# A change to a kernel

A Trainium2 kernel in raw Bass. Each change is traced through the code before it is run; then its result is given, and at the end why.

## The inputs

From the reference program:

~~~python
D_MODEL = 1024
BATCH = 1
SEQ = 512
DEPTH = 1
GRID_W = 64
PLE_DIM = 256
ATT_HEADS = 8
ATT_KV_HEADS = 2
HEAD_DIM = 128
Q_BLOCK = 128
ROPE_THETA = 10000.0
DN_HEADS = 8
DN_DK = 128
DN_DV = 128
CONV_K = 5
CHUNK = 64
EPS = 1e-6
ATT_W = ATT_HEADS * HEAD_DIM
KV_W = ATT_KV_HEADS * HEAD_DIM
DN_KW = DN_HEADS * DN_DK
DN_VW = DN_HEADS * DN_DV
IN_SIZES = (ATT_W, KV_W, KV_W, ATT_W,
            DN_KW, DN_KW, DN_VW, 2 * DN_HEADS, 2 * DN_HEADS, DN_VW,
            D_MODEL, D_MODEL)
IN_W = ATT_W + 2 * KV_W + ATT_W + 2 * DN_KW + DN_VW + 4 * DN_HEADS + DN_VW + 2 * D_MODEL
CTX_LEN = 256
GLA_HEADS = 4
GLA_DK = 64
GLA_DV = 128
GLA_WIDTH = GLA_HEADS * GLA_DV
GATE_RANK = 16
GATE_NORMALIZER = 16.0
POOL_WINDOWS = (2, 4, 8, 16)
POOL_GROUP = 128
POOL_WIDTH = POOL_GROUP * len(POOL_WINDOWS)
MIX_WIDTH = GLA_WIDTH + POOL_WIDTH
Q_COLS = GLA_HEADS * GLA_DK
K_COLS = GLA_HEADS * GLA_DK
V_COLS = GLA_WIDTH
G_COLS = GLA_WIDTH
A_COLS = 2 * GATE_RANK
OFF_K = Q_COLS
def setup_inputs(seed=0):
    out = dict(first_inputs(seed))
    for name, value in second_inputs(seed + 1).items():
        if name != "x":
            out[name + "_2"] = value
    return out
def setup_inputs(seed=0):
    import zlib
    import numpy as np
    out = dict(_drawn_inputs(seed))
    spreads = {}
    factors = {'q_norm': 7.639,
     'k_norm': 8.0,
     'ple_norm': 3.0,
     'norm1_g_2': 3.633,
     'b_decay_2': 3.991,
     'gla_norm_g_2': 23.201,
     'pool_scale_2': 15.747,
     'dn_norm': 5.037,
     'norm_post': 3.817,
     'norm2_g_2': 8.0}
    for name, (base, spread) in spreads.items():
        noise = np.random.default_rng([zlib.crc32(name.encode()), seed]).standard_normal(out[name].shape)
        drawn = base * np.exp(spread * noise) if base else spread * noise
        out[name] = __import__('jax').numpy.asarray(drawn.astype(out[name].dtype))
    for name, factor in factors.items():
        out[name] = (out[name] * factor).astype(out[name].dtype)
    return out
~~~

## The kernel

This version passes the check below. Parts that the changes do not touch are left out, as marked.

~~~python
import itertools
from contextlib import ExitStack
import numpy as np
import concourse.bass as bass
# ... lines 5 to 10 stand in the diff
P = 128
SEQ, DM = 512, 1024
NT = SEQ // P
KC = DM // P
EPS = 1e-6
HD = 128
# ... lines 17 to 21 left out
CTX = 256
NTC = CTX // P
CH2 = 64
H2, DK2, DV2 = 4, 64, 128
RANK = 16
GATE_NORM = 16.0
# ... lines 28 to 38 left out
CK = 64
NCK = SEQ // CK
C_ID, C_ONE, C_EPS = 0, 128, 256
C_SEL = C_EPS + 4
C_HEAD = C_SEL + 32
C_TA, C_TB, C_SAME = C_HEAD, C_HEAD + P, C_HEAD + 2 * P
# ... lines 45 to 52 stand in the diff
C_PAIR = C_REV + EPG
C_N = C_PAIR + 4
V_PRE, V_DN, V_N1, V_N2, V_GLA, V_PS, V_BADA, V_C, V_CC = 0, 8, 9, 17, 25, 26, 30, 78, 86
V_N = 94
def shape_constants():
    i = np.arange(P)
    p, f = i[:, None], i[None, :]
    c = np.zeros((P, C_N), np.float32)
    c[:, C_ID:C_ID + P] = p == f
    c[:, C_ONE:C_ONE + P] = 1.0
    same = p // CH2 == f // CH2
    up = p < CK
    c[:, C_TA:C_TA + P] = same & np.where(up, p <= f, p >= f)
    c[:, C_TB:C_TB + P] = same & np.where(up, p >= f, p <= f)
    c[:, C_SAME:C_SAME + P] = same
    fc = np.arange(CK)[None, :]
# ... lines 69 to 78 stand in the diff
    c[:, C_IOTA:C_IOTA + CAP] = np.arange(CAP)
    c[:, C_EPS + 3] = np.where(i < P - 1, NOWHERE, 2 * SEQ)
    c[:, C_TOK:C_TOK + 2 * NT] = p + P * (np.arange(2 * NT) // 2) + SEQ * (np.arange(2 * NT) % 2) - NOWHERE
    c[:, C_LT:C_LT + P] = p < f
    c[:, C_REV:C_REV + EPG] = EPG - np.arange(EPG)
    c[:, C_SEL:C_SEL + 32] = p % 32 == np.arange(32)[None, :]
    pair = np.arange(4)[None, :]
    c[:, C_PAIR:C_PAIR + 4] = (p // 64 == pair // 2) & (p % 32 == pair % 2)
    nf = HD // 4
    inv = (np.float32(ROPE_THETA) ** (-np.arange(nf, dtype=np.float32) / np.float32(nf))).astype(np.float32)
    t = np.arange(SEQ)
    ang = np.concatenate([(t // GRID_W).astype(np.float32)[:, None] * inv,
                          (t % GRID_W).astype(np.float32)[:, None] * inv], axis=1)
    rope = np.stack([np.cos(ang), np.sin(ang)], axis=1).astype(np.float32)
    rope = np.ascontiguousarray(rope.reshape(NT, P, 2, HD // 2).transpose(1, 0, 2, 3))
    def mean(n, w):
        m = np.zeros((n, n))
# ... lines 96 to 101 left out
    pool = np.zeros((len(WINDOWS), SEQ, SEQ))
    for g, w in enumerate(WINDOWS):
        pool[g] = (np.kron(mean(SEQ // GRID_W, w), mean(GRID_W, w)) - np.eye(SEQ)).T
    pool = pool.astype(np.float32).reshape(len(WINDOWS), NT, P, SEQ).transpose(2, 0, 1, 3)
    return c, rope, np.ascontiguousarray(pool)
def weight_order():
    blocks, slot_group = [], []
    def stream(key, name, col, n):
        blocks.append((key, name, col, n))
# ... lines 111 to 144 left out
    for key, col in ((("kv2", 0), O2_K), (("kv2", 1), O2_V), (("vp2", 0), O2_V + WC), (("vp2", 1), O2_P),
                     (("g2", 0), O2_G), (("g2", 1), O2_G + WC), (("qp2", 0), O2_Q), (("qp2", 1), O2_P + WC)):
# ... lines 147 to 152 left out
def laid_out(inputs):
# ... lines 154 to 167 left out
    kept = set(a) - {name for name, _, _ in wide} - {"p", "norm_pre", "dn_norm", "norm1_g_2", "norm2_g_2",
# ... lines 169 to 172 left out
class Lane:
    def __init__(self, eng, chain):
        self.eng, self.chain = eng, chain
        self.raised, self.followed = {}, {}
        self.i, self.per, self.at = None, {}, None
    def value(self, table, sem):
        n = table[sem]
        if self.i is None or not self.per.get((id(table), sem), 0):
            return n
        return self.i * self.per[(id(table), sem)] + n
    def did(self, ins, sem=None, also=()):
        sem = self.chain if sem is None else sem
        ins.then_inc(sem, 1)
        self.raised[sem] = self.raised.get(sem, 0) + 1
        self.eng.wait_ge(sem, self.value(self.raised, sem))
        for s in also:
            self.raise_(s)
    def go(self, ins, sem=None):
        sem = self.chain if sem is None else sem
        ins.then_inc(sem, 1)
        self.raised[sem] = self.raised.get(sem, 0) + 1
    def raise_(self, sem, n=1):
        self.raised[sem] = self.raised.get(sem, 0) + n
        self.eng.sem_inc(sem, n)
    def need(self, sem, n=1):
        self.followed[sem] = self.followed.get(sem, 0) + n
        self.eng.wait_ge(sem, self.value(self.followed, sem))
    def enter(self, i, raised, followed):
        self.i = i
        self.per = {}
        for s, n in raised.items():
            self.raised.setdefault(s, 0)
            self.per[(id(self.raised), s)] = n
# ... lines 206 to 208 left out
        self.at = (dict(self.raised), dict(self.followed))
    def done(self):
        self.i, self.per = None, {}
    def leave(self, turns):
        for table, before in ((self.raised, self.at[0]), (self.followed, self.at[1])):
            for s in table:
                per = self.per.get((id(table), s), 0)
                assert table[s] - before.get(s, 0) == per, (s, table[s] - before.get(s, 0), per)
                table[s] = before.get(s, 0) + turns * per
        self.i, self.per = None, {}
def build(nc, a, out, dumps):
    ctx = ExitStack()
    with ctx:
        def sb(name, *shape):
            return ctx.enter_context(nc.sbuf_tensor(name, [P, *shape], F32))
        def sem(name):
            return ctx.enter_context(nc.semaphore(name))
        const = sb("const", C_N)
        ident = const[:, C_ID:C_ID + P]
        ones = const[:, C_ONE:C_ONE + P]
        tri = [const[:, C_TA:C_TA + P], const[:, C_TB:C_TB + P]]
# ... lines 230 to 237 stand in the diff
        spare = const[:, C_EPS + 3:C_EPS + 4]
        fold = const[:, C_SEL:C_SEL + 32]
        fold_pair = const[:, C_PAIR:C_PAIR + 4]
        wslot01 = sb("wslot01", 2, KC * WC)
# ... lines 242 to 264 left out
        top = [0]
        def at(off, *shape):
            n = int(np.prod(shape))
            assert off + n <= ARENA, (off, n)
            top[0] = off + n
            v = arena[:, off:off + n]
            if len(shape) == 1:
                return v
            names = "abcde"[:len(shape)]
            return v.rearrange(f"p ({' '.join(names)}) -> p {' '.join(names)}",
                               **{k: s for k, s in zip(names[1:], shape[1:])})
# ... lines 276 to 294 left out
        top[0] = B + 76 * K
# ... lines 296 to 326 left out
        top[0] = D + 16 * K
# ... lines 328 to 367 left out
        hcT = at(16 * K, KC, CTX)
        ctxt = at(B + 56 * K, NTC, DM)
# ... lines 370 to 377 left out
        g2T = at(B + 8 * K, H2, SEQ)
        catT = at(B + 16 * K, KC, SEQ)
        k2 = at(B + 48 * K, NT + NTC, 256)
        v2 = at(top[0], NT + NTC, 512)
        p2 = at(top[0], NT, 512)
        a2T = at(top[0], SEQ + CTX)
# ... lines 384 to 387 left out
        la = at(top[0], NT + NTC, 512)
        G = top[0]
        pm = at(G, 2, NT, SEQ)
        top[0] = G + 2048
        kst_at = top[0]
        kst = at(top[0], NT + NTC, 512)
        sq4 = at(top[0], H2, SEQ)
# ... lines 395 to 401 stand in the diff
        sprev = at(16 * K, 2, 2, 8, P)
        wo23 = [extra[:, 0:KC * WC].rearrange("p (c n) -> p c n", n=WC), at(24 * K, KC, WC)]
        scm01, scm23 = at(G, 4, SEQ), at(B + 66 * K, 4, SEQ)
        scm = [scm01[:, n] for n in range(4)] + [scm23[:, n] for n in range(4)]
# ... lines 406 to 465 left out
        top[0] = Y + KC * 2 * DE
        wout = [wout01[:, 0], wout01[:, 1], at(top[0], 2, DM), at(top[0], 2, DM)]
        assert top[0] <= after_ygat
        top[0] = after_ygat
# ... lines 470 to 473 left out
        dummy = const[:, 0:DM]
        wout_early = {(RING, 0, 0): gtrow[:, :], (RING, 0, 1): const[:, C_HEAD:C_HEAD + DM],
# ... lines 476 to 499 left out
        psv = ctx.enter_context(nc.psum_tensor("psv", [P, 4, 512], F32))
        pss = ctx.enter_context(nc.psum_tensor("pss", [P, 4, 512], F32))
        names = """chain_v chain_s chain_p phase full_v free_v full_s free_s ld_const ld_vecs ld_rope
            ld_res ld_p ld_ctx ld_small ld_rowf ld_wrt ld_wo silu_z xn_ready hT_ready
            rs_in rs_out atok_ready rope_ready qkT_ready negmax_ready probs_ready probsn_ready pT_ready
            oT_ready oz_ready kT_ready ga_ready ga_step gg_ready gG_ready conv_ready silu_ready
# ... lines 506 to 512 stand in the diff
        s = {n: sem(n) for n in names}
        for n in """mix_kept kk_ready bx_ready be_ready bn_ready bsub_ready rhs_ready ex_ready e_ready cc_ready z_ready
                tte_ready tt_ready vb_ready r_ready vn_ready kdec_ready st_ready o_ready at_pre at_ready sum_ready qs_ready tap_ready rk_in rk_out bt_ready
# ... lines 516 to 529 left out
        for key, name, col, n in blocks:
            if n == 32:
                weights.append((key, a["w_db"].rearrange("p (c n) -> p c n", n=n), KC, n))
                continue
# ... lines 534 to 537 left out
        slot_of, before, turn_of, last = [], [], [], {}
        for end, many in slot_group:
            start = len(slot_of)
            for n in range(start, end):
                own = sum(weights[i][0] == "plep" for i in range(start, n))
                k = 4 if weights[n][0] == "plep" else (n - start - own) % many
                slot_of.append(k)
                before.append(last.get(k, (-1, 0))[0])
                turn_of.append(last.get(k, (-1, 0))[1] + 1)
# ... lines 547 to 629 left out
        def corner_c(v, u, j, n):
            o, c = {U_KV: ((k2, 0), (v2, 0)), U_VP: ((v2, WC), (p2, 0)), U_QP: ((q2tok, 0), (p2, WC))}[u][j]
# ... lines 632 to 634 left out
        def intra_job(n, hg):
            return V_CONV + 27 + 10 * n + (6 if n < NCK - 1 else 0) + hg
        def step_of(n):
            return (0, n) if n < NCK // 2 else (1, NCK - 1 - n)
        def chunk(q, x):
            c = NCK - 1 - q if x else q
            return slice(c * CK, (c + 1) * CK)
        HX = [slice(0, CK), slice(CK, P)]
        def off_block(g, x):
            lower = x == g
            i, j = (32, 0) if lower else (0, 32)
            return slice(x * CK + i, x * CK + i + 32), slice(x * CK + j, x * CK + j + 32), j, i
# ... lines 647 to 654 left out
        def over(v, m):
            return v.unsqueeze(1).broadcast_to([P, m, v.shape[1]])
        def by4(v):
            return v.rearrange("p (h n) -> p h n", h=4)
        S_DECAY = 191
        S_NORM = 225
        def reach(g, t):
            above = WINDOWS[g] // 2
# ... lines 663 to 683 stand in the diff
                b = inv_b[HX[x], g, :]
                rows_ = b.unsqueeze(2).broadcast_to([CK, 32, 32]) if x == g else b.unsqueeze(1).broadcast_to([CK, 32, 32])
                L.did(V.tensor_tensor(o, o, rows_, ALU.mult))
        def ones_of(L, V, g):
# ... lines 688 to 699 left out
        def await_stage(eng, n):
            eng.wait_ge(s["phase"], 3 * n)
            for r, many in stage_products[n].items():
                eng.wait_ge(s["full_" + r], many)
        block = ctx.enter_context(nc.Block())
        @block.tensor
        def _(pe):
# ... lines 707 to 711 left out
            def bank(r):
                n = jobs[r]
                if n >= 4:
                    pe.wait_ge(s["free_" + r], n - 3)
                jobs[r] += 1
                return banks[r][:, n % 4, :]
            def slot(key):
                n = at_slot[0]
                assert weights[n][0] == key, (weights[n][0], key)
# ... lines 721 to 745 left out
            def seven(u, x, part, term, first=False, by_token=False, lower=lambda: None, w=None):
# ... lines 747 to 755 left out
                def half(o, l, r, new, sig):
                    if by_token:
                        l, r = r, l
                    for j in range(2):
                        for c in range(4):
                            m = mm(o[:, j * HALF_T:(j + 1) * HALF_T], l[:, c, j * P:(j + 1) * P], r[:, c, :],
                                   start=new and j == 0 and c == 0, stop=j == 1 and c == 3,
                                   skip_group_check=True)
# ... lines 764 to 917 left out
            def key_query(n):
                g, q = step_of(n)
                o = bank("v")
                for h in range(NH):
                    for x in range(2):
                        ck = chunk(q, x)
# ... lines 924 to 984 left out
            for j in range(24 + 2):
# ... lines 986 to 1018 left out
                if j in KK_AT:
                    pe.wait_ge(s["silu_ready"], NH)
                    for q in KK_AT[j]:
                        o = bank("s")
                        for h in range(NH):
                            for x in range(2):
                                ck = chunk(q, x)
# ... lines 1026 to 1032 left out
            for n in range(NCK):
                more = n + 1 < NCK
                if n:
                    for hg in range(2):
                        pe.wait_ge(s["st_ready"], 4 * (n - 1) + 2 * hg + 2)
# ... lines 1038 to 1087 left out
            for t in range(NTC):
# ... lines 1089 to 1091 left out
            L.need(s["hc_ready"], NTC)
            L.need(s["half_ready"], NTC)
            wk, wv = slot(("kv2", 0)), slot(("kv2", 1))
            for t in range(NTC):
                token_tile("s", wk, t, hcT)
            for t in range(NTC):
                token_tile("s", wv, t, hcT)
            wv1 = slot(("vp2", 0))
            for t in range(NTC):
# ... lines 1101 to 1110 left out
            for src, n in ((h2T, SEQ), (hcT, CTX)):
# ... lines 1112 to 1120 left out
            assert jobs["s"] == S_DECAY, jobs["s"]
            for t in range(NT + NTC):
                mm(bank("s"), a2T[:, t * P:(t + 1) * P], wdec, start=True, stop=True).then_inc(s["full_s"], 1)
            seven(U_QP, h2T, part_c, term_c, by_token=True)
# ... lines 1125 to 1139 stand in the diff
                pe.wait_ge(s["ld_pm", g % 2], 16 * (g // 2 + 1))
                o = bank("v")
                for k in range(NT):
                    lo, hi = reach(g, k)
                    m = mm(o[:, lo:hi], p2[:, k, g * P:(g + 1) * P], pms[g][:, k, lo:hi], start=k == 0,
                           stop=k == NT - 1, skip_group_check=True)
# ... lines 1146 to 1150 left out
            L.need(s["la_ready"], NT + NTC)
# ... lines 1152 to 1169 left out
            def gate_row(c0):
                o = bank("s")
                for c in range(4):
                    m = mm(o[:, c * P:(c + 1) * P], mod[:, 16 + c0 + c, 0:1].broadcast_to([P, P]), ident,
# ... lines 1174 to 1203 stand in the diff
                    for t in range(NT):
                        tk = slice(t * P, (t + 1) * P)
                        m = [mm(o[hh][:, tk], kb[HX[hh], d, m2, tk], qb[HX[hh], d, m2, tk], start=True, stop=True)
# ... lines 1207 to 1227 stand in the diff
            wo2 = [slot(("wo2", 0)), slot(("wo2", 1))] + wo23
            pe.wait_ge(s["ld_wo"], 32)
            def logits(t):
                o = bank("v")
                L.need(s["h3_ready"])
# ... lines 1233 to 1238 left out
            def turn_x3(t):
                L.need(s["x3_raw"])
                turn_features(x3[:, t, :])
            L.need(s["sq2_ready"], H2)
            o = bank("s")
            for h in range(H2):
# ... lines 1245 to 1248 left out
            for b in range(4):
                for c in range(4, KC):
                    mm(first[b][:, 0:WC], catT[:, c, 0:P], wo2[b][:, c, :], start=(c == 4), stop=False)
                if b == 1:
                    L.need(s["o2_ready"])
                    assert jobs["s"] == S_NORM, jobs["s"]
                    for h in range(H2):
                        hq = slice(h * 32, (h + 1) * 32)
                        mm(bank("s"), fold[hq, 0:1].broadcast_to([32, P]), rr[hq, :], start=True, stop=True)\
                            .then_inc(s["full_s"], 1)
            L.need(s["cat_ready"], 4)
            for c in range(2):
                L.need(s["cat_ready"])
                for b in range(4):
                    mm(first[b][:, 0:WC], catT[:, c, 0:P], wo2[b][:, c, :], start=False, stop=False)
            L.need(s["cat_ready"], 2)
# ... lines 1265 to 1346 left out
            with pe.Fori(0, rounds) as r:
                round_v, round_s = [0], [0]
                def vbank():
                    n = v0 + round_v[0]
                    round_v[0] += 1
                    pe.wait_ge(s["free_v"], r * (4 * NP) + (n - 3))
                    return psv[:, n % 4, :]
                def sbank():
                    n = s0 + round_s[0]
                    round_s[0] += 1
                    pe.wait_ge(s["free_s"], r * (2 * NP) + (n - 3))
# ... lines 1358 to 1414 left out
            for t in MASKED:
# ... lines 1416 to 1419 left out
                if t in FOLDED:
                    for n, rows_ in enumerate((x3[:, t, :], ygat[:, 0, t, :], ygat[:, 1, t, :])):
                        if n:
                            pe.wait_ge(s["x3_raw"], NT + n)
# ... lines 1424 to 1429 left out
        def _(sp):
# ... lines 1431 to 1433 left out
            def stream_to(key):
                while True:
                    n = issued[0]
                    k, src, _, _ = weights[n]
                    if before[n] >= 0:
                        r, many = products_by["block", before[n]]
                        sp.wait_ge(s["full_" + r], many)
# ... lines 1441 to 1459 left out
            def save(t):
                sp.wait_ge(s["x3_ready"], t + 1)
                sp.dma_start(xn_dram[t * P:(t + 1) * P, :], x3n[:, t, :]).then_inc(s["ld_tile", t], 16)
                sp.dma_start(x3_dram[t * P:(t + 1) * P, :], x3[:, t, :]).then_inc(s["ld_tile", t], 16)
            def third_pair(t):
                sp.wait_ge(s["ld_tile", t], 48)
                sp.wait_ge(s["half_ready"], 2 * NT + NTC + t + 1)
# ... lines 1467 to 1540 left out
            r, many = products_by["block", len(weights) - 1]
            sp.wait_ge(s["full_" + r], many)
# ... lines 1543 to 1611 left out
        def _(act):
# ... lines 1613 to 1641 left out
            def turned(dst, t, gains, shifts):
                b = full()
                for c in range(4, KC):
                    o, src = dst[:, c, t * P:(t + 1) * P], b[:, (c - 4) * P:(c - 3) * P]
                    g = gains[:, c:c + 1]
                    if shifts is None:
                        ins = A(o, src, ACT.Copy, scale=g)
                    else:
                        ins = A(o, src, ACT.Identity, scale=g, bias=shifts[:, c:c + 1])
# ... lines 1651 to 1654 left out
            act.dma_start(const[:, 0:C_HEAD], a["c_masks"][:, 0:C_HEAD]).then_inc(s["ld_const"], 16)
# ... lines 1656 to 1680 left out
            def other_of(u, n, dst, func, sig=None, corner=corner):
                j, half = ((1, 1), (0, 1), (1, 0))[n]
# ... lines 1683 to 1688 left out
            def head_squares(u, j, n, sig):
                for tile in range(2 * n, 2 * n + 2):
                    for h in range(2 * (SEVEN[u][1] + j), 2 * (SEVEN[u][1] + j) + 2):
                        ins = A(jA[:, (2 * (tile % 2) + h % 2) * HD:(2 * (tile % 2) + h % 2 + 1) * HD], atok[:, tile, h * HD:(h + 1) * HD],
# ... lines 1693 to 1777 left out
            def off_second(n):
# ... lines 1779 to 1781 left out
                for x in range(2):
                    _, jb, _, ic = off_block(g, x)
                    L.did(A(dTT[jb, n % 2, :, ic:ic + 32], b[jb, 0:256].rearrange("p (h n) -> p h n", h=NH), ACT.Copy,
                            scale=-1.0), s["tt_ready"] if x else None, [s["free_s"]] if x else [])
# ... lines 1786 to 1825 left out
            for n in range(NCK):
                more = n + 1 < NCK
                g, q = step_of(n)
                for hg in range(2):
                    if 0 < n:
                        act.wait_ge(s["st_ready"], 4 * (n - 1) + 2 * hg + 2)
# ... lines 1832 to 1835 left out
                if n:
                    for hg in range(2):
# ... lines 1838 to 1840 left out
                        for h in range(hg * 4, hg * 4 + 4):
                            o = dQS[:, h, :] if g else oacc[:, q, h, :]
                            ins = A(o, b[:, (h % 4) * HD:(h % 4 + 1) * HD], ACT.Copy, scale=coef(co_eG, g, q, h))
# ... lines 1844 to 1856 left out
            act.wait_ge(s["vb_ready"], 2 * NCK)
# ... lines 1858 to 1918 left out
            L.did(A(ss[:, 32:32 + NT], ss[:, 32:32 + NT], ACT.Sqrt, bias=eps, scale=1.0 / DM), s["rs_out"])
            for n in range(2, 2 * NTC):
# ... lines 1921 to 1925 left out
            corner_of(U_KV, None, ACT.Copy, corner_c)
# ... lines 1927 to 1931 left out
            corner_of(U_VP, None, ACT.Copy, corner_c)
# ... lines 1933 to 1937 left out
            for t in range(NT + NTC):
                L.need(s["absz_ready"])
                L.did(A(zabs[t], zabs[t], ACT.Exp, scale=-1.0))
            L.need(s["full_s"], NT + NTC)
            seen[0] += NT + NTC
            hold_third(U_QP, held_d)
            for t in range(NT + NTC):
                L.did(A(zabs[t], zabs[t], ACT.Ln, bias=one), s["lz_ready"])
            corner_of(U_QP, None, ACT.Copy, corner_c)
            L.did(A(ss[:, 60:61], eps, ACT.Exp))
            act.sem_inc(s["phase"])
            for n in range(4):
                d, m2 = divmod(n, 2)
                if n == 2:
                    act.wait_ge(s["la_ready"], 4)
                    for j in range(2):
                        evict(q2T[:, j, :], SEQ, "k2_ready", ACT.Copy, scale=DK2 ** -0.5)
# ... lines 1955 to 1967 stand in the diff
            for g in range(4):
                b = full()
                L.did(A(catT[:, 4 + g, :], b, ACT.Copy, scale=cols[:, V_PS + g:V_PS + g + 1]), s["cat_ready"], [s["free_s"]])
# ... lines 1971 to 1976 stand in the diff
                L.did(A(sq4[:, h, :], b, ACT.Square), s["sq2_ready"])
                L.did(A(catT[:, h, :], b, ACT.Copy), s["rt2_ready"], [s["free_s"]])
            evict(rr, SEQ, "rt2_ready", ACT.Sqrt, bias=eps, scale=1.0 / DV2)
            L.need(s["full_s"], H2)
            seen[0] += H2
# ... lines 1982 to 1988 left out
            L.need(s["lg_ready"])
            L.did(A(lexp, lexp, ACT.Exp), s["lexp_ready"])
# ... lines 1991 to 1993 left out
            L.did(A(row_f[:, NP:], b[:, NP:ROUNDS * NP], ACT.Copy), s["lexp_ready"], [s["free_s"]])
# ... lines 1995 to 1999 left out
            def hid_turned(k, job):
                L.need(s["full_s"])
                L.did(A(hidT[:, k, :, :], pss[:, (q0 + job) % 4, 0:2 * P].rearrange("p (c n) -> p c n", c=2),
                        ACT.Copy), None, [s["hidT_ready"], s["free_s"]])
            raised = {s["sil_ready"]: NP, s["hidT_ready"]: NP, s["free_s"]: NP, s["chain_s"]: 2 * NP, s["mask_kept"]: 1}
            followed = {s["full_s"]: 2 * NP, s["sil_used"]: NP, s["mask_turned"]: 1}
            rounds = rounds_of(act)
            with act.Fori(0, rounds) as r:
                L.enter(r, raised, followed)
# ... lines 2009 to 2022 left out
            def root_of(n):
# ... lines 2024 to 2027 left out
                else:
                    act.wait_ge(s["x3_ready"], NT + n + 1 - sum(u in FOLDED for u in END[:n]))
# ... lines 2030 to 2033 left out
            for t in FOLDED:
                act.wait_ge(s["ld_tile", t], 96)
                for k in range(2):
                    ins = A(ygat[:, k, t, :], ygat[:, k, t, :], ACT.Copy, scale=ewt[:, t, k:k + 1])
# ... lines 2038 to 2041 left out
        def _(pool):
            L = Lane(pool, s["chain_p"])
            TT = nc.gpsimd.tensor_tensor
# ... lines 2045 to 2078 left out
            def keys(n, hg):
                g, q = step_of(n)
                if n:
                    pool.wait_ge(s["st_ready"], 4 * (n - 1) + 2 * hg + 2)
# ... lines 2083 to 2198 left out
            last_part(U_KV, part_c)
            nc.gpsimd.memset(wdec, 0.0).then_inc(s["zeroed"], 1)
            for u in range(U_VP, U_QP + 1):
# ... lines 2202 to 2207 stand in the diff
                    bounds_check=SEQ, oob_is_err=False).then_inc(s[f"xg_k{k}"], 16)
            def scatter(k, rows_):
                nc.gpsimd.indirect_dma_start(
                    y_dram, bass.IndirectOffsetOnAxis(ycol[:, k:k + 1], 0), rows_, None,
                    bounds_check=2 * SEQ, oob_is_err=False).then_inc(s[f"st_y{k}"], 16)
            def list_rows(col, k, rows_):
                nc.gpsimd.tensor_copy(col[:, k:k + 1], rows_).then_inc(s["icol_ready"], 1)
# ... lines 2215 to 2231 left out
            later = slice(NP, ROUNDS * NP)
# ... lines 2233 to 2235 left out
            L.did(TT(row_k[:, later], row_k[:, later], row_f[:, later], ALU.add))
# ... lines 2237 to 2239 left out
            L.did(TT(last_in, last_in, ewt, ALU.mult))
            L.did(TT(last_wt, pick[:, :, :, NE - 2:NE], last_in.unsqueeze(3).broadcast_to([P, NT, 2, 2]), ALU.mult))
# ... lines 2242 to 2267 left out
        def _(dve):
# ... lines 2269 to 2284 left out
            def mul(o, x, y, *sig):
                L.did(V.tensor_tensor(o, x, y, ALU.mult), *sig)
            def add(o, x, y, *sig):
                L.did(V.tensor_tensor(o, x, y, ALU.add), *sig)
            def scale(o, x, c, *sig):
# ... lines 2290 to 2412 left out
            dve.wait_ge(s["free_v"], L.raised[s["free_v"]])
# ... lines 2414 to 2533 left out
            def right_side(n, hg, b, also):
                g, q = step_of(n)
                dve.wait_ge(s["vb_ready"], 2 * n + hg + 1)
                for h in range(hg * 4, hg * 4 + 4):
                    ins = V.scalar_tensor_tensor(dVB[:, h, :], b[:, (h % 4) * HD:(h % 4 + 1) * HD],
# ... lines 2539 to 2543 left out
            for n in range(NCK):
# ... lines 2545 to 2560 left out
                if more:
                    for hg in range(2):
                        for x in range(2):
# ... lines 2564 to 2566 left out
                                L.did(V.tensor_copy(state[:, d, hg * 4:hg * 4 + 4, :], by4(b)), s["st_ready"],
                                      [s["free_v"]])
                                continue
                            for h in range(hg * 4, hg * 4 + 4):
                                v = state[:, d, h, :]
                                ins = V.scalar_tensor_tensor(v, v, coef(co[:, 6 + x, :], g, q, h),
# ... lines 2573 to 2726 left out
            dve.wait_ge(s["half_ready"], 2 * NT + NTC)
# ... lines 2728 to 2733 left out
            for c0, n in ((0, SEQ), (SEQ, CTX)):
                b = full()
                L.did(V.tensor_copy(a2T[:, c0:c0 + n], b[:, 0:n]), s["a2_ready"], [s["free_v"]])
# ... lines 2737 to 2741 left out
            for t in range(NT + NTC):
                dve.wait_ge(s["full_s"], S_DECAY + t + 1)
                add(la[:, t, :], pss[:, (S_DECAY + t) % 4, :], bdec, None, [s["free_s"]])
            for t in range(NT + NTC):
                z = la[:, t, :]
                L.did(V.scalar_tensor_tensor(zabs[t], z, -1.0, z, ALU.mult, ALU.max), s["absz_ready"])
            add_second(U_QP, held_d)
            for t in range(NT + NTC):
                L.need(s["lz_ready"])
                z = la[:, t, :]
# ... lines 2752 to 2754 left out
            def decayed(n):
                d, m2 = divmod(n, 2)
                L.need(s["bexp_ready"], 2)
                mul(qb[:, d, m2, :], q2T[:, m2, :], eb[:, n % 2, :])
                mul(kb[:, d, m2, :], k2T[:, m2, :], enb[:, n % 2, :], s["qb_ready"])
            def pooled(g):
                L.did(V.tensor_copy(pmTs[:, g, :], full()), s["mT_ready"], [s["free_v"]])
            def state_keys(t):
# ... lines 2763 to 2768 stand in the diff
            decayed(1)
            decayed(2)
            decayed(3)
            pooled(1)
            for t in STATES[0:4]:
                state_keys(t)
            pooled(2)
            for t in STATES[4:6]:
# ... lines 2777 to 2802 stand in the diff
                L.did(V.scalar_tensor_tensor(o, o, cols[:, V_GLA:V_GLA + 1], g2T[:, h, :], ALU.mult, ALU.mult))
            L.need(s["rt2_ready"])
            L.did(V.reciprocal(rr, rr), s["o2_ready"])
            for h in range(H2):
                dve.wait_ge(s["full_s"], S_NORM + H2)
                mul(catT[:, h, :], catT[:, h, :], pss[:, (S_NORM + h) % 4, :], s["cat_ready"], [s["free_s"]])
# ... lines 2809 to 2811 left out
            def turned_x3(t):
                turned(h3T, t, gain[:, 16:24], None, "h3_ready")
            def logits(t):
                b = full()
                L.did(V.scalar_tensor_tensor(lg[:, t, :], b[:, 0:NG + NE], ss[:, t:t + 1], lshift, ALU.mult, ALU.add),
                      s["free_v"])
# ... lines 2818 to 2820 left out
            for t in range(NT):
                for b2 in range(4):
                    if t and b2 == 2:
                        turned_x3(t - 1)
                    cs = slice(b2 * WC, (b2 + 1) * WC)
                    b = full()
                    mul(tmp, b[:, 0:WC], gtrow[:, cs], s["free_v"])
                    add(x1[:, t, cs], x1[:, t, cs], tmp, s["x3_raw"] if b2 == 3 else None)
# ... lines 2829 to 2832 left out
                if t < NT - 1:
                    norm(t)
                    scale(x3n[:, t, :], x3[:, t, :], ss[:, t:t + 1], s["x3_ready"])
            turned_x3(NT - 1)
            norm(NT - 1)
            scale(x3n[:, NT - 1, :], x3[:, NT - 1, :], ss[:, NT - 1:NT], s["x3_ready"])
# ... lines 2839 to 2862 left out
            L.did(V.tensor_tensor(lexp[:, :, NG], e2, e1, ALU.subtract), s["lg_ready"])
# ... lines 2864 to 2886 left out
            L.did(V.tensor_reduce(tmax[:, 2:3], b[:, NT * NE:(NT + 1) * NE], AXX, ALU.max), s["free_v"])
# ... lines 2888 to 2913 left out
            def to_xe(b, k, h):
                o = xe[:, k, h * 4:h * 4 + 4, :]
                for c in range(4):
                    ins = V.tensor_scalar(o[:, c, :], b[:, c * P:(c + 1) * P], gsp[:, 0, h * 4 + c:h * 4 + c + 1],
# ... lines 2918 to 2931 left out
            raised = {s["hid_ready"]: NP, s["free_v"]: 4 * NP, s["free_s"]: NP, s["sil_used"]: NP, s["xe_ready"]: 2 * NP,
# ... lines 2933 to 3003 left out
~~~

## The check

Each version is built for the chip and then run in the instruction-level simulator with its race detector on. The run must end, and the outputs must be finite and agree with the reference within bounds. A version can fail by a data race, a semaphore race, a deadlock, NaN or inf, wrong values, a read of memory that it has not written, or a refusal by the build. The simulator fills memory that was never written with NaN and refuses most reads of bytes that still belong to an earlier tile. The race detector takes semaphore waits and drains, with what follows from them, as order. Queue order serves between TensorE's matmuls and transposes, except in the row-tile case below; on another engine it does not order a compute instruction's write after an earlier compute instruction's read, whatever the distance. It also counts as data races, when nothing orders them, two engines on one PSUM bank and 32-partition quadrant, reads included; two matmuls from different row tiles of one tiling mode into one bank and quadrant; and two Pool instructions in which different Q7 cores both read or both write the same 16 partitions, the cores being counted from each operand's start partition. A wait on an engine's compute instruction covers its earlier compute instructions. Most reads of SBUF or PSUM bytes last written under another tensor's name are refused, padding included.

## Change 1, to the kernel above

~~~diff
--- before.py
+++ after.py
@@ -5,6 +5,7 @@
 from concourse import mybir
 F32 = mybir.dt.float32
 U32 = mybir.dt.uint32
+I32 = mybir.dt.int32
 ALU = mybir.AluOpType
 ACT = mybir.ActivationFunctionType
 AXX = mybir.AxisListType.X
@@ -45,8 +46,10 @@
 C_TC = C_HEAD + 3 * P
 C_DG = C_TC + 2 * CK
 C_BLE = C_DG + CK
-C_BGE, C_BGT, C_BLT = C_BLE + P, C_BLE + 2 * P, C_BLE + 3 * P
-C_IOTA = C_BLE + 4 * P
+C_BGE, C_BGT = C_BLE + P, C_BLE + 2 * P
+C_SUMS = C_BLE + 3 * P
+GSUM = P + 2
+C_IOTA = C_SUMS + 2 * GSUM
 C_TOK = C_IOTA + CAP
 C_LT = C_TOK + 2 * NT
 C_REV = C_LT + P
@@ -69,10 +72,14 @@
     c[:, C_TC:C_TC + CK] = np.where(up, p % CK <= fc, p % CK >= fc)
     c[:, C_TC + CK:C_TC + 2 * CK] = np.where(up, p % CK >= fc, p % CK <= fc)
     c[:, C_DG:C_DG + CK] = (p % CK) // 32 == fc // 32
-    c[:, C_BLE:C_BLE + P] = same & (p <= f)
-    c[:, C_BGE:C_BGE + P] = same & (p >= f)
-    c[:, C_BGT:C_BGT + P] = same & (p > f)
-    c[:, C_BLT:C_BLT + P] = same & (p < f)
+    c[:, C_BLE:C_BLE + P] = p <= f
+    c[:, C_BGE:C_BGE + P] = p >= f
+    c[:, C_BGT:C_BGT + P] = p > f
+    for d, (sums, half) in enumerate(((p <= f, p < CH2), (p >= f, p >= CH2))):
+        o = C_SUMS + d * GSUM
+        c[:, o:o + P] = sums.astype(np.float32) - half
+        c[:, o + P:o + P + 1] = 1.0
+        c[:, o + P + 1:o + P + 2] = half
     c[:, C_EPS] = EPS
     c[:, C_EPS + 1] = HD * EPS
     c[:, C_EPS + 2] = 1.0
@@ -230,8 +237,9 @@
         same = const[:, C_SAME:C_SAME + P]
         tri64 = [const[:, C_TC + g * CK:C_TC + (g + 1) * CK] for g in range(2)]
         diag32 = const[:, C_DG:C_DG + CK]
-        blk = [const[:, C_BLE:C_BLE + P], const[:, C_BGE:C_BGE + P]]
-        blk_rest = [const[:, C_BGT:C_BGT + P], const[:, C_BLT:C_BLT + P]]
+        kept = [const[:, C_BLE:C_BLE + P].bitcast(I32), const[:, C_BGE:C_BGE + P].bitcast(I32)]
+        sums_of = [const[:, C_SUMS + d * GSUM:C_SUMS + (d + 1) * GSUM] for d in range(2)]
+        rest_of = [const[:, C_BGT:C_BGT + P], const[:, C_LT:C_LT + P]]
         eps = const[:, C_EPS:C_EPS + 1]
         eps128 = const[:, C_EPS + 1:C_EPS + 2]
         one = const[:, C_EPS + 2:C_EPS + 3]
@@ -395,7 +403,7 @@
         top[0] -= H2 * SEQ
         eb = at(top[0], 2, SEQ)
         enb = at(top[0], 2, SEQ)
-        dec2 = at(top[0], 2, 2, 12)
+        dec2 = at(top[0], 2, 2, NT + NTC, 2)
         swork = at(top[0], 2, 2, 2, P)
         qb = at(0, 2, 2, SEQ)
         kb = at(8 * K, 2, 2, SEQ)
@@ -506,7 +514,7 @@
             half_ready row_ready sq_ready on_ready dz_ready mixT_ready sums_ready
             x1_ready x1T_ready x2_ready mod_ready h2_ready hc_ready mT_ready
             k2_ready a2_ready absz_ready lz_ready la_ready bexp_ready qb_ready kexp_ready kst_ready
-            sprev_ready sc_ready o2_ready sq2_ready rt2_ready cat_ready x3_raw x3_ready h3_ready lg_ready
+            sprev_ready sc_ready scm_ready o2_ready sq2_ready rt2_ready cat_ready x3_raw x3_ready h3_ready lg_ready
             lexp_ready ld_out half_win win_used wout_used ld_gs yb_ready hidT_ready sil_ready hid_ready out_ready picked_ready icol_ready rows_saved first_ready
             table_ready index_ready xg_k0 xg_k1 xe_ready st_y0 st_y1
             turns_ready sil_used zeroed dbp_ready mask_turned mask_kept last_ready""".split()
@@ -663,21 +671,16 @@
             below = WINDOWS[g] - 1 - above
             r = P // GRID_W
             return max(0, r * t - below) * GRID_W, min(SEQ // GRID_W, r * t + r + above) * GRID_W
-        def chunk_at(d, n):
-            c = n if n < 4 else n - 4
-            if d:
-                c = (3 if n < 4 else 7) - c
-            return (NT if n < 4 else 0) + c // 2, c % 2
-        def chunk_col(d, n):
-            t, u = chunk_at(d, n)
-            return 2 * t + u
+        def tile_at(d, n):
+            if n < NTC:
+                return NT + (NTC - 1 - n if d else n)
+            return NT + NTC - 1 - n if d else n - NTC
         def state_at(d, m2, n):
-            if n < 4:
+            if n < NTC:
                 return swork[:, n % 2, d, m2, :]
-            if n == 12:
-                return None
-            t, u = chunk_at(d, n)
-            return sprev[:, d, m2, 2 * t + u, :]
+            return sprev[:, d, m2, tile_at(d, n), :]
+        LAST_STATE = NT + NTC - 1
+        DELTA_STATES = 4 * (NCK - 1)
         def scale_rows(eng, L, V, g):
             for x in range(2):
                 o = inv_N[HX[x], g, :, :]
@@ -1125,15 +1128,18 @@
             def decay_sums(n):
                 d, m2 = divmod(n, 2)
                 col = d * 256 + m2 * P
-                for t0, many in ((0, NT), (NT, NTC)):
-                    o = bank("s")
-                    for t in range(many):
-                        m = mm(o[:, t * P:(t + 1) * P], la[:, t0 + t, col:col + P], blk[d], start=True, stop=True)
+                for tiles in (range(NT - 1), range(NT - 1, NT + NTC)):
+                    o, at_ = bank("s"), 0
+                    for t in tiles:
+                        r = sums_of[d] if t < NT else sums_of[d][:, P:]
+                        n_ = GSUM if t < NT else 2
+                        m = mm(o[:, at_:at_ + n_], la[:, t, col:col + P], r, start=True, stop=True)
+                        at_ += n_
                     m.then_inc(s["full_s"], 1)
             def decay_rests(t):
                 o = bank("s")
                 for d in range(2):
-                    m = mm(o[:, d * 256:(d + 1) * 256], blk_rest[d], la[:, t, d * 256:(d + 1) * 256],
+                    m = mm(o[:, d * 256:(d + 1) * 256], rest_of[d], la[:, t, d * 256:(d + 1) * 256],
                            start=True, stop=True)
                 m.then_inc(s["full_s"], 1)
             def pool(g):
@@ -1174,30 +1180,29 @@
                            start=True, stop=True)
                 m.then_inc(s["full_s"], 1)
             L.need(s["k2_ready"])
-            for n in range(12):
-                if n in (0, 4, 6):
+            for n in range(LAST_STATE):
+                if n in (0, 2, 3):
                     L.need(s["kst_ready"], 2)
-                for g in {0: (0, 1), 1: (2,), 2: (3,)}.get(n, ()):
+                for g in {0: (0, 1), 1: (2, 3)}.get(n, ()):
                     pool_out(g)
-                if n in (3, 5):
-                    gate_row(0 if n == 3 else 4)
-                if n == 9:
+                if n in (2, 3):
+                    gate_row(0 if n == 2 else 4)
+                if n == 4:
                     pe.wait_ge(s["ld_wrt"], 32)
                     o = bank("s")
                     product(o[:, 0:NG + NE], [(mod[:, 24 + c, 0:1].broadcast_to([P, P]), wrt[:, c, :])
                                               for c in range(KC)]).then_inc(s["full_s"], 1)
                 for d in range(2):
-                    t, u = chunk_at(d, n)
+                    t = tile_at(d, n)
                     o = bank("v")
-                    tok = slice(u * CH2, (u + 1) * CH2)
                     for m2 in range(2):
                         for hh in range(2):
                             h = 2 * m2 + hh
-                            m = mm(o[HX[hh], m2 * P:(m2 + 1) * P], kst[tok, t, d * 256 + h * 64:d * 256 + (h + 1) * 64],
-                                   v2[tok, t, h * P:(h + 1) * P], start=True, stop=True)
+                            m = mm(o[HX[hh], m2 * P:(m2 + 1) * P], kst[:, t, d * 256 + h * 64:d * 256 + (h + 1) * 64],
+                                   v2[:, t, h * P:(h + 1) * P], start=True, stop=True)
                     m.then_inc(s["full_v"], 1)
-                if n % 2 == 0 and n < 2 * H2:
-                    m2, d = divmod(n // 2, 2)
+                if n < 2 * 2:
+                    m2, d = divmod(n, 2)
                     if n == 0:
                         L.need(s["qb_ready"], 4)
                     o = [bank("v"), bank("v")]
@@ -1207,21 +1212,22 @@
                              for hh in range(2)]
                     for hh in range(2):
                         m[hh].then_inc(s["full_v"], 1)
-            L.need(s["sc_ready"], 2 * H2)
-            L.need(s["sprev_ready"])
             for m2 in range(2):
+                L.need(s["scm_ready"], 2)
                 o = [bank("s"), bank("s")]
+                for hh in range(2):
+                    h = 2 * m2 + hh
+                    for t in range(NT):
+                        tk = slice(t * P, (t + 1) * P)
+                        mm(o[hh][:, tk], v2[:, t, h * P:(h + 1) * P], scm[2 * h][:, tk],
+                           start=t == 0, stop=False, skip_group_check=True)
+                if m2 == 0:
+                    L.need(s["sprev_ready"], 2 * 2 * NT)
                 for d in range(2):
-                    for hh in range(2):
-                        h = 2 * m2 + hh
-                        for t in range(NT):
-                            tk = slice(t * P, (t + 1) * P)
-                            mm(o[hh][:, tk], v2[:, t, h * P:(h + 1) * P], scm[2 * h + d][:, tk],
-                               start=(d == 0 and t == 0), stop=False, skip_group_check=True)
-                    for c in range(8):
-                        ck = slice(c * CH2, (c + 1) * CH2)
-                        m = [mm(o[hh][:, ck], sprev[HX[hh], d, m2, c, :], qb[HX[hh], d, m2, ck], start=False,
-                                stop=(d == 1 and c == 7), skip_group_check=True) for hh in range(2)]
+                    for t in range(NT):
+                        tk = slice(t * P, (t + 1) * P)
+                        m = [mm(o[hh][:, tk], sprev[HX[hh], d, m2, NT + t, :], qb[HX[hh], d, m2, tk], start=False,
+                                stop=(d == 1 and t == NT - 1), skip_group_check=True) for hh in range(2)]
                 for hh in range(2):
                     m[hh].then_inc(s["full_s"], 1)
             products_by["attention", 0] = jobs["s"]
@@ -1955,13 +1961,19 @@
                 b = full()
                 if n >= 2:
                     act.wait_ge(s["qb_ready"], n - 1)
-                L.did(A(eb[:, n % 2, :], b, ACT.Exp, scale=1.0 / GATE_NORM))
-                L.did(A(enb[:, n % 2, :], b, ACT.Exp, scale=-1.0 / GATE_NORM))
-                ends = b.rearrange("p (c i) -> p c i", i=CH2)[:, :, CH2 - 1 if d == 0 else 0]
-                L.did(A(dec2[:, d, m2, 0:8], ends, ACT.Exp, scale=1.0 / GATE_NORM), s["bexp_ready"], [s["free_s"]])
+                b = b[:, 0:(NT - 1) * GSUM].rearrange("p (t i) -> p t i", i=GSUM)
+                most = slice(0, (NT - 1) * P)
+                L.did(A(eb[:, n % 2, most].rearrange("p (t i) -> p t i", i=P), b[:, :, 0:P], ACT.Exp,
+                        scale=1.0 / GATE_NORM))
+                L.did(A(enb[:, n % 2, most].rearrange("p (t i) -> p t i", i=P), b[:, :, 0:P], ACT.Exp,
+                        scale=-1.0 / GATE_NORM))
+                L.did(A(dec2[:, d, m2, 0:NT - 1, :], b[:, :, P:GSUM], ACT.Exp, scale=1.0 / GATE_NORM), s["bexp_ready"],
+                      [s["free_s"]])
                 b = full()
-                ends = b[:, 0:CTX].rearrange("p (c i) -> p c i", i=CH2)[:, :, CH2 - 1 if d == 0 else 0]
-                L.did(A(dec2[:, d, m2, 8:12], ends, ACT.Exp, scale=1.0 / GATE_NORM), s["bexp_ready"], [s["free_s"]])
+                L.did(A(eb[:, n % 2, (NT - 1) * P:], b[:, 0:P], ACT.Exp, scale=1.0 / GATE_NORM))
+                L.did(A(enb[:, n % 2, (NT - 1) * P:], b[:, 0:P], ACT.Exp, scale=-1.0 / GATE_NORM))
+                L.did(A(dec2[:, d, m2, NT - 1:, :].rearrange("p t k -> p (t k)"), b[:, P:P + 2 * (1 + NTC)], ACT.Exp,
+                        scale=1.0 / GATE_NORM), s["bexp_ready"], [s["free_s"]])
             for t in STATES:
                 evict(kst[:, t, :], 512, "kexp_ready", ACT.Exp, scale=1.0 / GATE_NORM)
             L.did(A(ss[:, 60:61], eps, ACT.Sqrt))
@@ -1971,6 +1983,13 @@
             for c0 in (0, 512):
                 evict(gtrow[:, c0:c0 + 512], 512, None)
             evict(lshift, NG + NE, None)
+            for n in range(NTC, NT + NTC):
+                for d in range(2):
+                    t = tile_at(d, n)
+                    act.wait_ge(s["st_ready"], DELTA_STATES + 2 * (n - NTC) + d + 1)
+                    for m2 in range(2):
+                        L.did(A(sprev[:, d, m2, NT + t, :], sprev[:, d, m2, t, :], ACT.Copy,
+                                scale=dec2[:, d, m2, t, 1:2]), s["sprev_ready"])
             L.need(s["qb_ready"], 4)
             for h in range(H2):
                 b = full()
@@ -2202,6 +2221,10 @@
                 parts(u, part_c)
                 last_part(u, part_c)
             pool.sem_inc(s["phase"], 2)
+            for m2 in range(2):
+                L.need(s["sc_ready"], 4)
+                for h in (2 * m2, 2 * m2 + 1):
+                    L.did(TT(scm[2 * h], scm[2 * h], scm[2 * h + 1], ALU.add), s["scm_ready"])
             def gather(k, rows_):
                 nc.gpsimd.indirect_dma_start(
                     xg[:, k, :], None, xn_dram, bass.IndirectOffsetOnAxis(rows_, 0),
@@ -2763,6 +2786,8 @@
                 L.need(s["kexp_ready"])
                 kv = kst[:, t, :].rearrange("p (d n) -> p d n", d=2)
                 mul(kv, kv, k2[:, t, :].unsqueeze(1).broadcast_to([P, 2, 256]), s["kst_ready"])
+            for d, c in enumerate((C_BLE, C_BGE)):
+                L.did(V.tensor_scalar(kept[d], const[:, c:c + P], -1.0, None, ALU.mult))
             dve.wait_ge(s["k2_ready"], 4)
             decayed(0)
             pooled(0)
@@ -2777,26 +2802,21 @@
                 state_keys(t)
             pooled(3)
             L.did(V.memset(swork[:, 0, :, :, :], 0.0))
-            for n in range(12):
+            assert L.raised[s["st_ready"]] == DELTA_STATES, L.raised[s["st_ready"]]
+            for n in range(LAST_STATE):
                 for d in range(2):
                     b = full()
-                    c = chunk_col(d, n)
-                    if n == 11:
-                        L.raise_(s["free_v"])
-                        continue
-                    ins = [V.scalar_tensor_tensor(state_at(d, m2, n + 1), state_at(d, m2, n), dec2[:, d, m2, c:c + 1],
+                    t = tile_at(d, n)
+                    ins = [V.scalar_tensor_tensor(state_at(d, m2, n + 1), state_at(d, m2, n), dec2[:, d, m2, t, 0:1],
                                                   b[:, m2 * P:(m2 + 1) * P], ALU.mult, ALU.add) for m2 in range(2)]
                     L.go(ins[0])
-                    if d:
-                        L.did(ins[1], s["free_v"])
-                    else:
-                        L.go(ins[1], s["free_v"])
-                if n % 2 == 0 and n < 2 * H2:
-                    m2, d = divmod(n // 2, 2)
+                    L.did(ins[1], s["st_ready"] if n + 1 >= NTC else None, [s["free_v"]])
+                if n < 2 * 2:
+                    m2, d = divmod(n, 2)
                     for hh in range(2):
                         b = full()
-                        mul(by4(scm[2 * (2 * m2 + hh) + d]), by4(b), over(blk[d], 4), s["sc_ready"], [s["free_v"]])
-            L.raise_(s["sprev_ready"])
+                        L.did(V.tensor_tensor(by4(scm[2 * (2 * m2 + hh) + d].bitcast(I32)), by4(b.bitcast(I32)),
+                                              over(kept[d], 4), ALU.bitwise_and), s["sc_ready"], [s["free_v"]])
             for h in range(H2):
                 L.need(s["rt2_ready"])
                 o = catT[:, h, :]
~~~

### Trace

1. Hunks in order.
 - `I32` is added. `C_BLT` goes, `C_SUMS` (2 × 130 columns) comes, so `C_IOTA` and later columns shift by 132.
 - Masks become whole-tile (128 tokens) instead of 64-token blocks.
 - `kept`, `sums_of`, `rest_of` replace `blk`, `blk_rest`.
 - `dec2` goes from 2·2·12 to 2·2·6·2 floats. `scm_ready` is a new semaphore.
 - `tile_at`, `state_at`, `LAST_STATE` = 5 and `DELTA_STATES` = 28 replace the chunk helpers.
 - PE: decay sums, rests, a state loop of 5 trips, output products.
 - ACT: exponentials, and scaled copies into `sprev[..., NT + t]`.
 - Pool: adds of score pairs. DVE: `kept` conversion, state loop, bitwise masks.

2. Constant layout. C_HEAD = 256+4+32 = 292, C_TC = 676, C_DG = 804, C_BLE = 868, C_BGE = 996, C_BGT = 1124, C_SUMS = 1252, C_IOTA = 1512 (was 1380). `const` grows by 528 bytes a partition. The space total cannot be formed from the printed lines. The early output weights land on `C_HEAD:C_HEAD + DM`, columns 292 to 1316, so C_LT at 1512 and beyond survives for routing as before.

3. Are the new sums right? For direction 0, column f holds `(p <= f) - (p < 64)`: minus the sum over f+1..63 for early f, the sum over 64..f for late f. Column 128 is the total, 129 the half. An inter-tile term needs S·exp(cum), which equals S·exp(half)·exp(centred). ACT copies with `scale=dec2[:, d, m2, t, 1:2]`, the half. The state update uses index 0, the total. Direction 1 mirrors it with p >= f and p >= 64. Rests are p > f and p < f, the decay still to come. The algebra holds.

4. Decay banks. The first bank holds tiles 0..2 at 0, 130, 260, ending at 390. The second holds tile 3 at 0..130, then tiles 4 and 5 with 2 columns each, ending at 134. ACT reads `b[:, 0:390]` as 3 × 130, then `b[:, 0:128]` and `b[:, 128:134]`; the six values match `dec2[:, d, m2, 3:, :]`. Each matmul is its own group, so clearing the bank's bits loses nothing; the Trainium skill's PSUM page says only bits, not data, are cleared. Two `bexp_ready` increments per n meet `L.need(s["bexp_ready"], 2)`, the second after the last write of eb and enb.

5. State loop. n=0: tiles 4 and 5; n=1: 5 and 4; n=2: 0 and 3; n=3: 1 and 2; n=4: 2 and 1. PE takes two `kst_ready` at n = 0, 2, 3, matching the first use of each pair if STATES runs 4,5,0,3,1,2, the order which the old trips 0, 4, 6 also demand. State 5 goes to tiles 3 and 0, so each direction fills all four. State 0 is `swork[:, 0]`, zeroed; state 1 is `swork[:, 1]`; later ones are `sprev`.

6. Does `st_ready` count right? The earlier phase raises 2·2 per trip for 7 trips, 28, and the build asserts it. n=1..4 add 8, ending at 36. ACT waits 29, 30, ..., 36, one per (n, d), each raised by the second m2 instruction. The first m2 instruction is earlier on DVE, so the wait covers it. ACT then raises `sprev_ready` 4·2·2 = 16; PE needs `2 * 2 * NT` = 16. All counts meet.

7. V banks. PE takes two state banks per trip, then two score banks for n<4; DVE takes `full()` in the same order, 18 in all, and raises `free_v` for each. Score pairs are (0,0),(0,1),(1,0),(1,1). On the S side PE does pool outputs at n=0 and 1, gates at 2 and 3, the `lshift` product at 4; ACT consumes in that order before its `sprev` copies. DVE waits on no ACT product inside the loop, so no cycle forms. The S job count keeps its number for the S_NORM assertion: two output banks per m2 as before.

8. Scores and masks. `V.tensor_scalar(kept[d], ..., -1.0, None, ALU.mult)` turns 1.0 into -1.0, stored as int32 -1, all ones; zero stays zero. PSUM bits ANDed with that keep the float or give +0, even where a rejected element overflowed. The skill's page on raw-bit mode says AND is exact on the 32-bit lane. Output is SBUF, one PSUM input, 4-byte types: legal. kb is stationary, so rows are keys, and p <= f is causal for direction 0.

9. Pool adds. `sc_ready` is raised four times for m2=0 (heads 0 and 1, both directions) before m2=1; Pool needs 4 each. Operands are SBUF and each add is waited on. PE needs two `scm_ready` per m2 before reading `scm[2 * h]`. All earlier Pool work precedes this block and nothing shown ahead of the scores needs Pool's later work.

10. Memory reuse. With K at 256 floats, `scm23` at B+66K fits p2 exactly (k2 ends B+54K, v2 ends B+66K); p2's readers are the pool products, and DVE has taken `pooled(3)` before any score. `sprev` holds 4096 floats from 16K, over `hcT`; hcT's PE readers precede the decay products that ACT and DVE have waited on. `wo23[1]` at 24K overlaps direction 1 of `sprev`; its load's wait is left out, but `products_by["attention", 0]` is recorded after the last `sprev` product, and those follow ACT and DVE through `sprev_ready`. sq4 overlays eb and enb, not dec2, and ACT still needs four `qb_ready`.

11. Output groups. start is only at t=0 in each bank; later tiles find cleared bits and overwrite, then the `sprev` products add. The 64-row products of the two hh go to different banks, so row tiles do not share one.

12. Could a stale reader meet the integer bits in C_BLE and C_BGE? PE no longer uses those columns in shown lines. `dummy = const[:, 0:DM]` reaches column 1024, so it includes all-ones words, NaN as fp32. Its use is left out; no failure can be derived from it.

13. Overlap of DVE's conversion with other accesses: it is in place, same width and waited on, ahead of the first mask read. No shown engine touches these columns then.

14. Weighing: counts, banks, algebra and reuse all close. The riskiest new access is ACT's copy within `sprev`, closed by `act.wait_ge(s["st_ready"], DELTA_STATES + 2 * (n - NTC) + d + 1)`. The open residue is `dummy` over the rewritten masks and the small space growth. The forecast is that the version passes.

Verdict before the run: it passes the check (chance of passing: 70 in 100).

### Result

The version produced NaN or inf.

~~~text
NonfiniteError: const has 11462 nan elements, 8.74481201171875%
~~~

## Trying a fix

Step 12 names it: `dummy` spans 128 × 1024 words, of which 11462 are 8.7448 percent. `C_BLE` contributes 8256 all-ones words, and columns 996 to 1023 of `C_BGE` 3206. Moving both integer masks beyond column 1024 leaves every possible reader of `dummy` finite floats.

~~~diff
--- before.py
+++ after.py
@@ -46,9 +46,10 @@
 C_TC = C_HEAD + 3 * P
 C_DG = C_TC + 2 * CK
-C_BLE = C_DG + CK
-C_BGE, C_BGT = C_BLE + P, C_BLE + 2 * P
-C_SUMS = C_BLE + 3 * P
+C_BGT = C_DG + CK
+C_SUMS = C_BGT + P
 GSUM = P + 2
-C_IOTA = C_SUMS + 2 * GSUM
+C_BLE = C_SUMS + 2 * GSUM
+C_BGE = C_BLE + P
+C_IOTA = C_BGE + P
 C_TOK = C_IOTA + CAP
 C_LT = C_TOK + 2 * NT
~~~

`C_BGT` starts at 868, `C_SUMS` at 996, `C_BLE` at 1256 and `C_BGE` at 1384, so `dummy` ends before either integer mask. `C_IOTA` stays at 1512, so the space total and later columns are unchanged. All printed users follow the names. The early output weights still end at 1316, over columns finished before routing. The remaining risk is a left-out wide read of `const` or a later fault that the NaN hid. Chance of passing: 85 in 100.

The patched version passed the check.

The pass confirms that moving both integer masks past column 1024 removes the NaN words from the read. It does not show which instruction reads `dummy`, and the patched version was not run on a chip. It cures the fault, adds no waits and gives up nothing of the change. The view from `C_HEAD` still covers the first 60 columns of `C_BLE`. That those are finished before routing was a guess at left-out lines.

## Why change 1 failed

Bits written through `bitcast(I32)` stay in the fp32 tensor that holds them, and a later F32 read takes them as floats. An all-ones word is NaN. That a read of such words fails the check is inferred from the message; the mask bits are sound for `ALU.bitwise_and`.

Before the change `blk` held only 0.0 and 1.0 there, so the masks put no NaN into `dummy`. Whether a chip's results suffer depends on what is done with `dummy`, which the printed lines do not settle.

The trace in hindsight. Step 12 saw the all-ones words inside `dummy`, then set them aside with "no failure can be derived from it". That treated the missing reader as harmless. Printed facts leaned the other way: `C_BLE` is 868, so 156 mask columns lie inside the 1024, and the check fails on NaN. `dummy` is also made beside `wout_early` and the later stage's buffers, which suggests a use after the masks. The exact reader was not needed to rank NaN first.

Step 13 asked only who touches the columns at the time of the write, not who reads them later as F32. Step 2 has a slip: column 1512 is `C_IOTA`, and `C_LT` lies after it. The patched version keeps the in-place conversion and only changes where the masks lie.

To carry over. When a change stores integer masks inside a shared fp32 tensor, list every wider fp32 view of that tensor and check whether its column range covers the masks, since all-ones words are NaN to any fp32 read.
